# A change to a kernel

A Trainium2 kernel in Tile. Each change is traced through the code before it is run; then its result is given, and at the end why.

## The inputs

From the reference program:

~~~python
D_MODEL = 1024
BATCH = 1
SEQ = 128
DEPTH = 1
DEC_BATCH = 1
DEC_SEQ = 2048
PAST_LEN = 128
GRID_W = 64
N_MIXERS = 2
HGRN_EXPAND = 128
HGRN_HEADS = D_MODEL // HGRN_EXPAND
HGRN_DK = HGRN_EXPAND
HGRN_DV = D_MODEL // HGRN_HEADS
CHUNK = 32
N_HGRN = (DEPTH + N_MIXERS - 1) // N_MIXERS
N_CONV = DEPTH // N_MIXERS
CONV_W = 3
D_FF = 2816
N_MOD = 6
EPS = 1e-6
kernel_name = "hybrid_hgrn2_shortconv_dit_step"
_drawn_inputs = setup_inputs
def setup_inputs(seed: int = 0) -> dict:
    key = jax.random.key(seed)
    ks = jax.random.split(key, 22)
    hk = HGRN_HEADS * HGRN_DK
    hv = HGRN_HEADS * HGRN_DV
    def nrm(k, shape, scale):
        return jax.random.normal(k, shape, jnp.float32) * scale
    return {
        "x_prompt": nrm(ks[0], (BATCH, SEQ, D_MODEL), 1.0),
        "x_sample": nrm(ks[1], (DEC_BATCH, DEC_SEQ, D_MODEL), 1.0),
        "state_hgrn": nrm(ks[2], (DEC_BATCH, N_HGRN, 2, HGRN_HEADS, HGRN_DK, HGRN_DV), 0.5),
        "c": nrm(ks[3], (DEC_BATCH, D_MODEL), 1.0),
        "c_ctx": nrm(ks[4], (D_MODEL,), 1.0),
        "ada_w": nrm(ks[5], (DEPTH, D_MODEL, N_MOD * D_MODEL), 0.5 * D_MODEL ** -0.5),
        "ada_b": nrm(ks[6], (DEPTH, N_MOD * D_MODEL), 0.02),
        "norm_mix_w": 1.0 + nrm(ks[7], (DEPTH, D_MODEL), 0.05),
        "norm_ffn_w": 1.0 + nrm(ks[8], (DEPTH, D_MODEL), 0.05),
        "hgrn_w_in": nrm(ks[9], (N_HGRN, D_MODEL, 3 * hk + 2 * hv), D_MODEL ** -0.5),
        "hgrn_lower_bounds": nrm(ks[10], (2, N_HGRN + 1, hk), 0.1),
        "hgrn_gnorm_w": 1.0 + nrm(ks[11], (N_HGRN, HGRN_DV), 0.05),
        "hgrn_w_out": nrm(ks[12], (N_HGRN, hv, D_MODEL), hv ** -0.5),
        "sconv_w_in": nrm(ks[13], (N_CONV, D_MODEL, 3 * D_MODEL), D_MODEL ** -0.5),
        "sconv_conv_w": nrm(ks[14], (N_CONV, CONV_W, D_MODEL), CONV_W ** -0.5),
        "sconv_conv_b": nrm(ks[15], (N_CONV, D_MODEL), 0.01),
        "sconv_w_out": nrm(ks[16], (N_CONV, D_MODEL, D_MODEL), D_MODEL ** -0.5),
        "ffn_w_up": nrm(ks[17], (DEPTH, D_MODEL, 2 * D_FF), D_MODEL ** -0.5),
        "ffn_conv_w": nrm(ks[18], (DEPTH, CONV_W, D_FF), CONV_W ** -0.5),
        "ffn_conv_b": nrm(ks[19], (DEPTH, D_FF), 0.01),
        "ffn_w_down": nrm(ks[20], (DEPTH, D_FF, D_MODEL), D_FF ** -0.5),
        "final_norm_w": 1.0 + nrm(ks[21], (D_MODEL,), 0.05),
    }
def setup_inputs(seed=0):
    import zlib
    import numpy as np
    out = dict(_drawn_inputs(seed))
    spreads = {}
    factors = {'state_hgrn': 8.0, 'norm_ffn_w': 4.145, 'hgrn_gnorm_w': 5.545, 'ffn_conv_b': 26.512}
    for name, (base, spread) in spreads.items():
        noise = np.random.default_rng([zlib.crc32(name.encode()), seed]).standard_normal(out[name].shape)
        drawn = base * np.exp(spread * noise) if base else spread * noise
        out[name] = __import__('jax').numpy.asarray(drawn.astype(out[name].dtype))
    for name, factor in factors.items():
        out[name] = (out[name] * factor).astype(out[name].dtype)
    return out
~~~

## The kernel

This version passes the check below. Parts that the changes do not touch are left out, as marked.

~~~python
from contextlib import ExitStack
import concourse.bass as bass
import concourse.tile as tile
from concourse import mybir
from concourse.masks import make_identity
from concourse._compat import with_exitstack
F32 = mybir.dt.float32
F16 = mybir.dt.float16
U32 = mybir.dt.uint32
AF = mybir.ActivationFunctionType
ALU = mybir.AluOpType
PSUM = bass.MemoryType.PSUM
DRAM = bass.MemoryType.DRAM
P = 128
D = 1024
KT = D // P
HEADS = 8
NLAT = 2048
NCTX = 128
NTOK = NLAT + NCTX
NCB = 22
ROW = 64
# ... lines 23 to 25 left out
PIECES = [(0, 512), (512, 512), (1024, 512), (1536, 512), (2048, 128)]
CTX = 4
PV_ADAB = 0
PV_NM = 48
PV_NF = 56
PV_FW = 64
# ... lines 32 to 36 left out
PV_N = 209
# ... lines 38 to 53 left out
):
    nc = tc.nc
    V = nc.vector
    A = nc.scalar
    T = nc.tensor
    G = nc.gpsimd
    sb = ctx.enter_context(tc.tile_pool(name="sb", bufs=1))
    ps = ctx.enter_context(tc.tile_pool(name="ps", bufs=4, space=PSUM))
    dr = ctx.enter_context(tc.tile_pool(name="dr", bufs=1, space=DRAM))
    uid = [0]
    def tl(shape, dt, tag, bufs=1):
        uid[0] += 1
        return sb.tile(shape, dt, tag=tag, name=f"{tag}_{uid[0]}", bufs=bufs)
    def pt(shape, tag, dt=F32):
# ... lines 68 to 84 stand in the diff
    V.tensor_copy(I16, I32)
    ones = tl([P, P], F32, "ones")
    G.memset(ones, 1.0)
    mh = tl([P, 4], F32, "mh")
    G.memset(mh, -0.5)
    m32 = tl([P, 512], F32, "m32")
    G.memset(m32, 0.0)
    G.memset(m32.rearrange("p (b c) -> p b c", c=32)[:, :, 0:1], 1.0)
    mk = tl([P, 2, 64], F32, "mk")
    G.memset(mk, 1.0)
    for hf in range(2):
        sl = slice(64 * hf, 64 * hf + 64)
        G.affine_select(out=mk[sl, 0], in_=mk[sl, 0], compare_op=ALU.is_ge, fill=0.0,
                        base=0, pattern=[[1, 64]], channel_multiplier=-1)
        G.affine_select(out=mk[sl, 1], in_=mk[sl, 1], compare_op=ALU.is_ge, fill=0.0,
                        base=0, pattern=[[-1, 64]], channel_multiplier=1)
# ... lines 101 to 103 left out
    pv = tl([P, PV_N], F32, "pv")
    nc.sync.dma_start(pv, pvec)
    cst = tl([P, 2, KT], F32, "cst")
    lbx = tl([P, 2, 2, 8], F32, "lbx")
    lbv = pv[:, PV_LB : PV_LB + 32].rearrange("p (d i h) -> p d i h", d=2, i=2)
    lbm = tl([P, 2, 8], F32, "lbm")
    V.tensor_tensor(lbm, lbv[:, :, 0], lbv[:, :, 1], ALU.max)
    for i in range(2):
        V.tensor_tensor(lbx[:, :, i], lbv[:, :, i], lbm, ALU.subtract)
    A.activation(lbx, lbx, AF.Exp)
    V.tensor_tensor(lbm, lbx[:, :, 0], lbx[:, :, 1], ALU.add)
    V.reciprocal(lbm, lbm)
# ... lines 116 to 125 stand in the diff
    cws = tl([P, 66], F32, "cws")
    V.tensor_scalar_mul(cws, pv[:, PV_CW : PV_CW + 66], IWS)
    mod = tl([P, 48, 2], F32, "mod")
    def ada_add(j0, j1, acc):
        V.tensor_tensor(
            mod[:, j0:j1], acc,
            pv[:, PV_ADAB + j0 : PV_ADAB + j1].unsqueeze(2).to_broadcast([P, j1 - j0, 2]),
            ALU.add)
    def ada_first(chunk):
        pr = [pt([2, 512], "pj") for _ in range(2)]
        for k in range(KT):
            raw = rt([P, D], F32, "wp")
            nc.sync.dma_start(raw, ada01[chunk, k])
            for i in range(2):
                T.matmul(pr[i], cst[:, :, k], raw[:, i * 512 : (i + 1) * 512],
                         start=(k == 0), stop=(k == KT - 1))
        row = rt([2, D], F32, "wr")
        for i in range(2):
            A.activation(row[:, i * 512 : (i + 1) * 512], pr[i], AF.Copy)
        pc = pt([P, KT, 2], "sc")
        for k in range(KT):
            T.transpose(pc[:, k], row[:, k * P : (k + 1) * P], I32[:2, :2])
        ada_add(8 * chunk, 8 * chunk + 8, pc)
    def ada_one(j):
        raw = rt([P, D], F32, "wr")
        nc.sync.dma_start(raw, adaT[(j - 16) * P : (j - 15) * P, :])
        for s in range(2):
            junk = rt([P, D], F16, "og")
            V.scalar_tensor_tensor(junk, raw, 1.0, cs[s], ALU.mult, ALU.mult,
                                   accum_out=mod[:, j, s : s + 1])
    wmod = tl([P, 2, 8, 2], F32, "wmod")
    def norm_scale(i, col, chunk):
# ... lines 158 to 174 stand in the diff
        pr = pt([1, 512], "pj")
        for k in range(KT):
            sq = rt([P, 512], F32, tags[k % len(tags)])
            A.activation(sq[:, :n], xs[k][:, :n], AF.Square)
            T.matmul(pr[:, :n], ones[:, 0:1], sq[:, :n], start=(k == 0), stop=(k == KT - 1))
        row = rt([1, 512], F32, "og")
        A.activation(row[:, :n], pr[:, :n], AF.Copy)
        pss = pt([P, 4], "sc")
        for j in range(nb):
            T.matmul(pss[:, j : j + 1], row[:, j * P : (j + 1) * P], ones[0:1, 0:1],
                     start=True, stop=True)
        return pss
    def sumsq(xs, n, tags, eng):
        nb = n // P
        acc = rt([P, 512], F32, tags[2])
        A.activation(acc[:, :n], xs[0][:, :n], AF.Square)
        for k in range(1, KT):
            sq = rt([P, 512], F32, tags[k % 2])
            A.activation(sq[:, :n], xs[k][:, :n], AF.Square)
            eng.tensor_tensor(acc[:, :n], acc[:, :n], sq[:, :n], ALU.add)
        pss = pt([P, 4], "sc")
        for j in range(nb):
            T.matmul(pss[:, j : j + 1], acc[:, j * P : (j + 1) * P], ones[:, 0:1],
                     start=True, stop=True)
        return pss
    def modulated(xs, bc, n, i, chunk, s, alloc, ttag):
        hs = []
# ... lines 202 to 211 left out
    def load_w(src, dsthi, dstlo, scale=WS):
# ... lines 213 to 217 left out
        else:
            A.activation(dsthi, r3, AF.Identity, scale=scale)
        V.scalar_tensor_tensor(dstlo, r3, scale, dsthi, ALU.mult, ALU.subtract)
    def mm3(out, whl, hhl, n, first, last):
        T.matmul(out, whl[0], hhl[:, 0, :n], start=first, stop=False)
        T.matmul(out, whl[0], hhl[:, 1, :n], start=False, stop=False)
        T.matmul(out, whl[1], hhl[:, 0, :n], start=False, stop=last)
    H = {}
    XS = {}
    def load_x(p):
        t0, n = PIECES[p]
# ... lines 229 to 267 stand in the diff
        return t.rearrange("p (b h c) -> p b h c", h=2, c=64)
    def qtr(t):
        return t.rearrange("p (b h g c) -> p b h g c", h=2, g=2, c=32)
    PC = {}
    spill = {}
    WT = {}
    def head_weights(hd):
        wq = []
        for i in range(3):
            w = rt([P, 2, KT, P], F16, "wp")
            load_w(w_in[hd, i], w[:, 0], w[:, 1])
            wq.append(w)
        wvg = [rt([P, KT, 2 * P], F16, "wp") for _ in range(2)]
        for i in range(2):
            load_w(w_in[hd, 3 + i], wvg[0][:, :, i * P : (i + 1) * P],
                   wvg[1][:, :, i * P : (i + 1) * P])
        WT[hd] = (wq, wvg)
    def project_in(hd, p, part):
        t0, n = PIECES[p]
        nb = n // P
        hp = H[p]
        small = n != 512
        wq, wvg = WT[hd]
        st = PC.setdefault((hd, p), {})
        for i in ((0, 1), (2,))[part]:
            pj = pt([P, 512], "pj")
            for k in range(KT):
                mm3(pj[:, :n], (wq[i][:, 0, k], wq[i][:, 1, k]), hp[k], n, k == 0, k == KT - 1)
            if i == 0:
# ... lines 297 to 305 stand in the diff
        sg = tl([P, n], F32, "sgc", 2) if small else rt([P, 512], F32, "sg")
        for j0 in range(0, nb, 2):
            m = min(2, nb - j0)
            pj = pt([P, 2, 2, P], "pj")
            for jj in range(m):
                tok = slice((j0 + jj) * P, (j0 + jj + 1) * P)
                o = pj[:, :, jj, :]
                for k in range(KT):
                    T.matmul(o, hp[k][:, 0, tok], wvg[0][:, k], start=(k == 0), stop=False)
                    T.matmul(o, hp[k][:, 0, tok], wvg[1][:, k], start=False, stop=False)
                    T.matmul(o, hp[k][:, 1, tok], wvg[0][:, k], start=False, stop=(k == KT - 1))
            A.activation(vt[:, j0 * P : (j0 + m) * P].rearrange("p (b c) -> p b c", c=P),
                         pj[:, 0, :m], AF.Copy, scale=IWS)
            A.activation(sg[:, j0 * P : (j0 + m) * P].rearrange("p (b c) -> p b c", c=P),
# ... lines 320 to 344 stand in the diff
        D32 = W5[:, :, :, :, last]
        rD = tl([P, 2, 2, 2, 1], F32, "rD", 2)
        Dh = tl([P, 2, 2, 1], F32, "Dh", 2)
# ... lines 348 to 375 stand in the diff
        st = PC[hd, p]
        c = slice(u * nt, (u + 1) * nt)
        if u == 0:
            if p != CTX:
                st["op"] = rt([P, 512], F32, "op")
                st["qb"] = rt([P, 512], F32, "qb")
# ... lines 382 to 411 stand in the diff
                    cc_ = slice(j * P + 64 * hf, j * P + 64 * hf + 64)
# ... lines 413 to 426 stand in the diff
        for hf in range(2):
            sl = slice(64 * hf, 64 * hf + 64)
            V.tensor_tensor(Am[sl, :nb, hf], sel[sl, 0, :nb], sel[sl, 1, :nb], ALU.add)
# ... lines 430 to 466 stand in the diff
        n = nb * P
        st = PC[hd, p]
        op, sg = st["op"], st["sg"]
        ss = tl([P, 4], F32, "ss", 2)
        for j in range(nb):
            jk = tl([P, P], F32, "jk", 1)
            A.activation(jk, op[:, j * P : (j + 1) * P], AF.Square, accum_out=ss[:, j : j + 1])
        r = tl([P, 4], F32, "rs", 2)
        V.tensor_scalar(r[:, :nb], ss[:, :nb], 1.0 / P, EPS, ALU.mult, ALU.add)
        r2 = tl([P, 4], F32, "rs2", 2)
        G.tensor_tensor(r2[:, :nb], r[:, :nb], mh[:, :nb], ALU.pow)
        og = rt([P, 512], F32, "og")
        for j in range(nb):
            c = slice(j * P, (j + 1) * P)
            V.scalar_tensor_tensor(og[:, c], op[:, c], r2[:, j : j + 1], sg[:, c],
                                   ALU.mult, ALU.mult)
        o16 = rt([P, 2, 512], F16, "o16")
        A.activation(o16[:, 0, :n], og[:, :n], AF.Copy)
        V.tensor_tensor(o16[:, 1, :n], og[:, :n], o16[:, 0, :n], ALU.subtract)
        st["o16"] = o16
    def turn(hd, p):
        nb = PIECES[p][1] // P
        n = nb * P
        o16 = PC[hd, p]["o16"]
        pT = pt([P, 2, 512], "sc", F16)
        for i in range(2):
            for j in range(nb):
                c = slice(j * P, (j + 1) * P)
                T.transpose(pT[:, i, c], o16[:, i, c], I16)
        oT = rt([P, 2, 512], F16, "oT")
        A.activation(oT[:, :, :n], pT[:, :, :n], AF.Copy)
        sp = dr.tile([P, 2, n], F16, tag=f"sp{hd}_{p}", name=f"sp{hd}_{p}")
        nc.sync.dma_start(sp, oT[:, :, :n])
        spill[hd, p] = sp
    def back(hd, p):
        st = PC[hd, p]
        if p == CTX - 1:
            SB = rt([P, 4, P], F32, "SB")
            nc.sync.dma_start(SB[:, 3], state[1, hd])
            st["SB"] = SB
        SB, op, kvb, qb, D128 = st["SB"], st["op"], st["kvb"], st["qb"], st["D128b"]
        if p > 0:
            SBn = rt([P, 4, P], F32, "SB")
            PC[hd, p - 1]["SB"] = SBn
        for j in range(3, -1, -1):
            dst = SB[:, j - 1] if j > 0 else (SBn[:, 3] if p > 0 else None)
# ... lines 513 to 568 stand in the diff
    for i, chunk in enumerate((2, 5)):
        V.tensor_scalar_mul(g64[:, i], mod[:, 8 * chunk : 8 * chunk + 8], IWS)
    wo = []
    for m in range(KT):
        w = rt([P, 2, KT, P], F16, "wp")
        load_w(w_out[m], w[:, 0], w[:, 1], gw64)
        wo.append(w)
    X = {}
# ... lines 577 to 593 stand in the diff
        t0, n = PIECES[p]
        X[p] = []
        for m in range(KT):
            x = tl([P, 512], F32, "H", 32) if n == 512 else tl([P, n], F32, "Hc", 8)
            nc.sync.dma_start(x, xT[m * P : (m + 1) * P, t0 : t0 + n])
            X[p].append(x)
    def project(p, heads, ms=range(KT)):
        n = PIECES[p][1]
        s = int(p == CTX)
        for m in ms:
            pj = pt([P, 512], "pj")
            for k in heads:
                mm3(pj[:, :n], (wo[m][:, 0, k], wo[m][:, 1, k]), OG[p, k], n,
                    k == heads[0], k == heads[-1])
            x = X[p][m]
# ... lines 609 to 664 stand in the diff
        cbias = pv[:, PV_CB + cb : PV_CB + cb + 1]
        pa = pt([P, 512], "pj")
        pg = pt([P, 512], "pj")
        for pp, w in ((pa, wa), (pg, wg)):
            for k in range(KT):
# ... lines 670 to 676 stand in the diff
                               ALU.mult, ALU.add)
        V.scalar_tensor_tensor(y3[:, :, : row - 1], a3[:, :, 1:], w2, y3[:, :, : row - 1],
                               ALU.mult, ALU.add)
        A.activation(y[:, :n], y[:, :n], AF.Silu)
        V.scalar_tensor_tensor(y[:, :n], pg[:, :n], IWS, y[:, :n], ALU.mult, ALU.mult)
        u = rt([P, 2, 512], F16, utag)
# ... lines 683 to 688 stand in the diff
            wa = rt([P, 2, KT, P], F16, "wp")
            load_w(w_up[cb, 0], wa[:, 0], wa[:, 1])
            wg = rt([P, 2, KT, P], F16, "wp")
            load_w(w_up[cb, 1], wg[:, 0], wg[:, 1])
            ws.append((wa, wg))
        wd = []
        for cb in (c2, c2 + 1):
# ... lines 696 to 714 stand in the diff
    from concourse.bass_utils import run_bass_kernel_spmd as run
    g = {k: np.asarray(v) for k, v in inputs.items()}
    f = np.ascontiguousarray
    def cols(a):
        return a.reshape(-1, P).T
    xT = f(np.concatenate([g["x_sample"][0], g["x_prompt"][0]], axis=0).T)
    ada01 = f(g["ada_w"][0][:, : 2 * D].reshape(KT, P, 2, D).transpose(2, 0, 1, 3))
    adaT = f(g["ada_w"][0][:, 2 * D :].T)
    cc = f(np.concatenate([g["c"], g["c_ctx"][None]], axis=0))
# ... lines 724 to 733 left out
    state = f(g["state_hgrn"][0, 0])
# ... lines 735 to 738 left out
    args = {k: nc.dram_tensor(k, a.shape, mybir.dt.from_np(a.dtype), kind="ExternalInput").ap()
            for k, a in arrays.items()}
    for k, shape in outs.items():
        args[k] = nc.dram_tensor(k, shape, F32, kind="ExternalOutput").ap()
# ... lines 743 to 747 left out
~~~

## The check

Each version is built for the chip and then run in the instruction-level simulator with its race detector on. The run must end, and the outputs must be finite and agree with the reference within bounds. A version can fail by a data race, a semaphore race, a deadlock, NaN or inf, wrong values, a read of memory that it has not written, or a refusal by the build. The simulator fills memory that was never written with NaN and refuses most reads of bytes that still belong to an earlier tile. Tile gives a tile its slot at its first write; tiles of one tag take their slots in the order in which the code first writes them, while other ready work may be reordered; a deadlock over slots is found when the kernel is built.

## Change 1, to the kernel above

~~~diff
--- before.py
+++ after.py
@@ -68,17 +68,29 @@
         uid[0] += 1
         return ps.tile(shape, dt, tag=tag, name=f"{tag}_{uid[0]}", bufs=4)
     BUFS = {
-        "q": 2, "f": 4, "v": 2, "k": 1, "W": 1, "V": 1, "qh": 1, "kh": 1, "ks": 1, "kT": 1,
+        "q": 2, "f": 2, "v": 2, "k": 1, "W": 1, "V": 1, "qh": 1, "kh": 1, "kT": 1,
         "SB": 2, "og": 1, "o16": 1, "oT": 1,
         "op": 5, "qb": 4, "kvb": 4, "sg": 5,
-        "qi": 2, "qx": 1, "kx": 1, "Am": 2, "SF": 3,
+        "q3": 2, "k3": 1, "qx": 1, "Am": 2, "SF": 3,
         "wp": 8, "wr": 2,
     }
     def rt(shape, dt, tag):
         return tl(shape, dt, tag, BUFS[tag])
-    EV = ["q", "q", "f", "f", "f", "f", "v", "v"]
-    OD = ["k", "W", "V", "qh", "kh", "ks", "kT", "op"]
     LV = ["op", "qb", "kvb", "sg"]
+    def eight(group, shape, dt):
+        if group == "lv":
+            return lambda k: rt(shape, dt, LV[k % 4])
+        tags = {"even": ["q", "q", "v", "v", "f", None, "f", None],
+                "odd": ["k", "W", "V", "qh", "kh", "kT", "k3", "op"]}[group]
+        pair = []
+        def get(k):
+            if tags[k] is None:
+                return pair[-1][:, 1]
+            if tags[k] == "f":
+                pair.append(rt([P, 2] + shape[1:], dt, "f"))
+                return pair[-1][:, 0]
+            return rt(shape, dt, tags[k])
+        return get
     I32 = tl([P, P], F32, "I32")
     make_identity(nc, I32)
     I16 = tl([P, P], F16, "I16")
@@ -116,10 +128,8 @@
     V.tensor_tensor(lbm, lbm, lbx[:, :, 0], ALU.mult)
     c0 = tl([P, 2, 8], F32, "c0")
     c1 = tl([P, 2, 8], F32, "c1")
-    c1n = tl([P, 2, 8], F32, "c1n")
     V.tensor_scalar(c0, lbm, 0.5, 0.5, ALU.mult, ALU.add)
     V.tensor_scalar(c1, lbm, -0.5, 0.5, ALU.mult, ALU.add)
-    V.tensor_scalar(c1n, lbm, 0.5, -0.5, ALU.mult, ALU.add)
     A.activation(cst, pv[:, PV_C : PV_C + 16].rearrange("p (s k) -> p s k", s=2), AF.Silu)
     gw64 = tl([P, 1], F32, "gw64")
     V.tensor_scalar_mul(gw64, pv[:, PV_GN : PV_GN + 1], WS)
@@ -158,17 +168,18 @@
         V.scalar_tensor_tensor(
             wmod[:, i], mod[:, 8 * chunk : 8 * chunk + 8], 1.0,
             pv[:, col : col + 8].unsqueeze(2).to_broadcast([P, 8, 2]), ALU.add, ALU.mult)
-    def rstd_bc(pss, n):
+    def rstd_bc(pss, n, tag):
         nb = n // P
         r = tl([P, 4], F32, "rs", 2)
         V.tensor_scalar(r[:, :nb], pss[:, :nb], 1.0 / D, EPS, ALU.mult, ALU.add)
         r2 = tl([P, 4], F32, "rs2", 2)
         G.tensor_tensor(r2[:, :nb], r[:, :nb], mh[:, :nb], ALU.pow)
+        dg = rt([P, 4, P], F32, tag)
+        V.tensor_tensor(dg[:, :nb], I32.unsqueeze(1).to_broadcast([P, nb, P]),
+                        r2[:, :nb].unsqueeze(2).to_broadcast([P, nb, P]), ALU.mult)
         bc = pt([P, 512], "sc")
         for j in range(nb):
-            dg = tl([P, P], F32, "dg", 1)
-            V.tensor_scalar_mul(dg, I32, r2[:, j : j + 1])
-            T.matmul(bc[:, j * P : (j + 1) * P], ones, dg, start=True, stop=True)
+            T.matmul(bc[:, j * P : (j + 1) * P], ones, dg[:, j], start=True, stop=True)
         return bc
     def sumsq_pe(xs, n, tags):
         nb = n // P
@@ -229,39 +240,23 @@
         XS[p] = []
         if p == CTX:
             xc = rt([P, KT, n], F32, "wr")
+            get = lambda k: xc[:, k]
+        else:
+            get = eight(("even", "odd", "lv", "lv")[p], [P, 512], F32)
         for k in range(KT):
-            if p == CTX:
-                x = xc[:, k]
-            else:
-                x = rt([P, 512], F32, (EV, OD, LV + LV, LV + LV)[p][k])
+            x = get(k)
             nc.sync.dma_start(x[:, :n], xT[k * P : (k + 1) * P, t0 : t0 + n])
             XS[p].append(x)
     def norm1(p, pss):
         n = PIECES[p][1]
-        bc = rstd_bc(pss, n)
+        bc = rstd_bc(pss, n, "o16")
         def alloc(k):
             if n == 512:
                 return tl([P, 2, 512], F16, "H", 32)
             return tl([P, 2, n], F16, "Hc", 8)
         H[p] = modulated(XS[p], bc, n, 0, 0, int(p == CTX), alloc, ["SB"])
     SQ = ["o16", "oT", "og", "SB"]
-    load_x(0)
-    ps0 = sumsq_pe(XS[0], 512, SQ)
-    ada_first(1)
-    ada_first(0)
-    norm_scale(0, PV_NM, 1)
-    load_x(1)
-    norm1(0, ps0)
     SQ3 = ["o16", "oT", "og"]
-    norm1(1, sumsq(XS[1], 512, SQ3, V))
-    load_x(2)
-    load_x(CTX)
-    cs = []
-    for s in range(2):
-        t = rt([P, D], F32, "wp")
-        nc.sync.dma_start(t, cc[s : s + 1, :].partition_broadcast(P))
-        A.activation(t, t, AF.Silu)
-        cs.append(t)
     def blk(t):
         return t.rearrange("p (b h c) -> p b h c", h=2, c=32)
     def half(t):
@@ -297,9 +292,13 @@
                 st["q"] = tl([P, n], F32, "qc", 1) if small else rt([P, 512], F32, "q")
                 A.activation(st["q"], pj[:, :n], AF.Silu, scale=IWS)
             else:
-                ft = tl([P, n], F32, "fc", 2) if small else rt([P, 512], F32, "f")
+                d = i - 1
+                if d == 0:
+                    st["f"] = tl([P, 2, n], F32, "fc", 1) if small else rt([P, 2, 512], F32, "f")
+                ft = st["f"][:, d]
                 A.activation(ft, pj[:, :n], AF.Tanh, scale=0.5 * IWS)
-                st["f", i - 1] = ft
+                A.activation(ft, ft, AF.Identity, bias=c0[:, d, hd : hd + 1],
+                             scale=c1[:, d, hd : hd + 1])
         if part == 0:
             return
         vt = tl([P, n], F32, "vc", 1) if small else rt([P, 512], F32, "v")
@@ -320,25 +319,20 @@
                          pj[:, 1, :m], AF.Silu, scale=IWS)
         st["v"] = vt
         st["sg"] = sg
-    def direction(hd, nb, d, qt, th, tiles):
+    def direction(nb, d, qt, f, k_, W, Vs, qh, kh, D128):
         n = nb * P
         a = d
         b = 1 - d
-        k_, W, Vs, qh, kh, ks, qi, qx, kx, D128 = tiles
-        V.tensor_scalar(k_, th, c1n[:, d, hd : hd + 1], c1[:, d, hd : hd + 1],
-                        ALU.mult, ALU.add)
-        V.tensor_scalar(th, th, c1[:, d, hd : hd + 1], c0[:, d, hd : hd + 1],
-                        ALU.mult, ALU.add)
         if d == 0:
-            V.tensor_tensor_scan(W, m32[:, :n], th, 1.0, ALU.max, ALU.mult)
+            V.tensor_tensor_scan(W, m32[:, :n], f, 1.0, ALU.max, ALU.mult)
             V.memset(Vs[:, n - 1 : n], 1.0)
-            V.tensor_tensor_scan(Vs[:, : n - 1][:, ::-1], th[:, 1:n][:, ::-1],
+            V.tensor_tensor_scan(Vs[:, : n - 1][:, ::-1], f[:, 1:n][:, ::-1],
                                  m32[:, 1:n], 1.0, ALU.mult, ALU.max)
             last = 31
         else:
-            V.tensor_tensor_scan(W[:, ::-1], m32[:, :n], th[:, ::-1], 1.0, ALU.max, ALU.mult)
+            V.tensor_tensor_scan(W[:, ::-1], m32[:, :n], f[:, ::-1], 1.0, ALU.max, ALU.mult)
             V.memset(Vs[:, 0:1], 1.0)
-            V.tensor_tensor_scan(Vs[:, 1:n], th[:, : n - 1], m32[:, 1:n], 1.0,
+            V.tensor_tensor_scan(Vs[:, 1:n], f[:, : n - 1], m32[:, 1:n], 1.0,
                                  ALU.mult, ALU.max)
             last = 0
         W5 = qtr(W)
@@ -348,28 +342,10 @@
         V.reciprocal(rD[:, :nb, :, :, 0], D32)
         V.tensor_tensor(Dh[:, :nb, :, 0], D32[:, :, :, 0], D32[:, :, :, 1], ALU.mult)
         V.tensor_tensor(D128, Dh[:, :nb, 0], Dh[:, :nb, 1], ALU.mult)
-        ha, hb = a, b
-        q5, k5, V5 = qtr(qt), qtr(k_), qtr(Vs)
-        qh5, kh5 = qtr(qh), qtr(kh)
-        qi5, ks5 = qtr(qi), qtr(ks)
-        qx4 = qx.rearrange("p b (g c) -> p b g c", g=2)
-        kx4 = kx.rearrange("p b (g c) -> p b g c", g=2)
-        def bc32(t, h, g):
-            return t[:, :nb, h, g].to_broadcast([P, nb, 32])
-        DW = W5[:, :, :, :, last : last + 1]
         V.tensor_tensor(blk(qh)[:, :, b], blk(qt)[:, :, b], blk(W)[:, :, b], ALU.mult)
         V.tensor_tensor(blk(kh)[:, :, a], blk(k_)[:, :, a], blk(Vs)[:, :, a], ALU.mult)
-        for h, dst in ((ha, qi5[:, :, ha]), (hb, qx4)):
-            V.tensor_tensor(dst[:, :, a], q5[:, :, h, a], W5[:, :, h, a], ALU.mult)
-            V.tensor_tensor(dst[:, :, b], qh5[:, :, h, b], bc32(DW, h, a), ALU.mult)
-            V.tensor_tensor(qh5[:, :, h, a], dst[:, :, a], bc32(rD, h, a), ALU.mult)
-        for h, dst in ((hb, ks5[:, :, hb]), (ha, kx4)):
-            V.tensor_tensor(dst[:, :, b], k5[:, :, h, b], V5[:, :, h, b], ALU.mult)
-            V.tensor_tensor(dst[:, :, a], kh5[:, :, h, a], bc32(DW, h, b), ALU.mult)
-            V.tensor_tensor(kh5[:, :, h, b], dst[:, :, b], bc32(rD, h, b), ALU.mult)
-        V.tensor_tensor(half(qi)[:, :, hb], qx, Dh[:, :nb, ha].to_broadcast([P, nb, 64]), ALU.mult)
-        V.tensor_tensor(half(ks)[:, :, ha], kx, Dh[:, :nb, hb].to_broadcast([P, nb, 64]), ALU.mult)
-    def unit(hd, p, u):
+        return W5, W5[:, :, :, :, last : last + 1], rD, Dh
+    def unit1(hd, p, u):
         t0, n = PIECES[p]
         nb = min(2, n // P)
         nt = nb * P
@@ -382,30 +358,58 @@
                 st["kvb"] = rt([P, 512], F32, "kvb")
             else:
                 st["op"] = tl([P, n], F32, "opc", 2)
-                st["qb"] = rt([P, 256], F32, "qi")
+                st["qb"] = tl([P, n], F32, "qbc", 1)
             st["D128b"] = tl([P, 4, 1], F32, "D128b", 6)
-        if p == 0 and u == 0:
-            S0 = rt([P, 2, P], F32, "SF")
-            nc.sync.dma_start(S0[:, 0], state[0, hd])
-            st["SF"] = S0
-        vt = st["v"][:, c]
         k_ = rt([P, 2, 256], F32, "k")
         W = rt([P, 2, 256], F32, "W")
         Vs = rt([P, 2, 256], F32, "V")
         qh = rt([P, 2, 256], F32, "qh")
         kh = rt([P, 2, 256], F32, "kh")
-        ks = rt([P, 2, 256], F32, "ks")
-        qx = rt([P, 2, 2, 64], F32, "qx")
-        kx = rt([P, 2, 2, 64], F32, "kx")
-        qif = rt([P, 256], F32, "qi")
-        D128f = tl([P, 2, 1], F32, "D128f", 2)
+        q3 = rt([P, 2, 3, 64], F32, "q3")
+        k3 = rt([P, 2, 2, 3, 64], F32, "k3")
+        qx = rt([P, 2, 64], F32, "qx")
+        D128f = tl([P, 2, 1], F32, "D128f", 3)
+        st["u", u] = {"q3": q3, "D128f": D128f}
+        qt = st["q"][:, c]
+        f = st["f"][:, :, c]
+        V.tensor_scalar(k_[:, :, :nt], f, -1.0, 1.0, ALU.mult, ALU.add)
+        for d in range(2):
+            a = d
+            b = 1 - d
+            ha, hb = a, b
+            D128 = D128f[:, :nb] if d == 0 else st["D128b"][:, u * nb : (u + 1) * nb]
+            kd, Wd, Vd, qhd, khd = (t[:, d, :nt] for t in (k_, W, Vs, qh, kh))
+            W5, DW, rD, Dh = direction(nb, d, qt, f[:, d], kd, Wd, Vd, qhd, khd, D128)
+            q5, k5, V5, qh5, kh5 = qtr(qt), qtr(kd), qtr(Vd), qtr(qhd), qtr(khd)
+            kk = k3[:, d, :nb].rearrange("p b h (g c) -> p b h g c", g=2)
+            k64 = kk[:, :, 2:0:-1] if d == 0 else kk[:, :, 1::-1]
+            def bc32(t, g):
+                return t[:, :nb, :, g].to_broadcast([P, nb, 2, 32])
+            V.tensor_tensor(k64[:, :, :, b], k5[:, :, :, b], V5[:, :, :, b], ALU.mult)
+            V.tensor_tensor(k64[:, :, :, a], kh5[:, :, :, a], bc32(DW, b), ALU.mult)
+            V.tensor_tensor(kh5[:, :, :, b], k64[:, :, :, b], bc32(rD, b), ALU.mult)
+            V.tensor_tensor(k3[:, d, :nb, 2 * d], k3[:, d, :nb, 2 - 2 * d],
+                            Dh[:, :nb, hb].to_broadcast([P, nb, 64]), ALU.mult)
+            if d == 0:
+                q64 = q3[:, :nb].rearrange("p b h (g c) -> p b h g c", g=2)[:, :, 1::-1]
+                V.tensor_tensor(q64[:, :, :, a], q5[:, :, :, a], W5[:, :, :, a], ALU.mult)
+                V.tensor_tensor(q64[:, :, :, b], qh5[:, :, :, b], bc32(DW, a), ALU.mult)
+                V.tensor_tensor(qh5[:, :, :, a], q64[:, :, :, a], bc32(rD, a), ALU.mult)
+                V.tensor_tensor(q3[:, :nb, 2], q3[:, :nb, 0],
+                                Dh[:, :nb, ha].to_broadcast([P, nb, 64]), ALU.mult)
+            else:
+                qb = st["qb"][:, c]
+                qb5 = qtr(qb)
+                qx4 = qx[:, :nb].rearrange("p b (g c) -> p b g c", g=2)
+                for h, dst in ((ha, qb5[:, :, ha]), (hb, qx4)):
+                    V.tensor_tensor(dst[:, :, a], q5[:, :, h, a], W5[:, :, h, a], ALU.mult)
+                    V.tensor_tensor(dst[:, :, b], qh5[:, :, h, b],
+                                    DW[:, :, h, a].to_broadcast([P, nb, 32]), ALU.mult)
+                    V.tensor_tensor(qh5[:, :, h, a], dst[:, :, a],
+                                    rD[:, :nb, h, a].to_broadcast([P, nb, 32]), ALU.mult)
+                V.tensor_tensor(half(qb)[:, :, hb], qx[:, :nb],
+                                Dh[:, :nb, ha].to_broadcast([P, nb, 64]), ALU.mult)
         tsc = pt([P, 3, 2, 64], "sc")
-        for d in range(2):
-            qi = qif[:, :nt] if d == 0 else st["qb"][:, c]
-            D128 = D128f[:, :nb] if d == 0 else st["D128b"][:, u * nb : (u + 1) * nb]
-            direction(hd, nb, d, st["q"][:, c], st["f", d][:, c],
-                      (k_[:, d, :nt], W[:, d, :nt], Vs[:, d, :nt], qh[:, d, :nt], kh[:, d, :nt],
-                       ks[:, d, :nt], qi, qx[:, d, :nb], kx[:, d, :nb], D128))
         for d in range(2):
             for j in range(nb):
                 for hf in range(2):
@@ -413,14 +417,13 @@
                     T.matmul(tsc[64 * hf : 64 * hf + 64, d, j], kh[:, d, cc_], qh[:, d, cc_],
                              start=True, stop=True)
         for j in range(nb):
-            for d in range(2):
-                T.matmul(tsc[64 * d : 64 * d + 64, 2, j], kx[:, d, j], qx[:, d, j],
-                         start=True, stop=True)
+            T.matmul(tsc[0:64, 2, j], k3[:, 0, j, 2], q3[:, j, 0], start=True, stop=True)
+            T.matmul(tsc[64:128, 2, j], k3[:, 1, j, 0], qx[:, j], start=True, stop=True)
         pk = pt([P, 2, 256], "sc")
         for d in range(2):
             for j in range(nb):
-                cc_ = slice(j * P, (j + 1) * P)
-                T.transpose(pk[:, d, cc_], ks[:, d, cc_], I32)
+                ks = k3[:, d, j, d : d + 2].rearrange("p h c -> p (h c)")
+                T.transpose(pk[:, d, j * P : (j + 1) * P], ks, I32)
         V.copy_predicated(sel[:, :, :nb], mku.unsqueeze(2).to_broadcast([P, 2, nb, 64]),
                           tsc[:, :2, :nb])
         Am = rt([P, 2, 2, 64], F32, "Am")
@@ -430,37 +433,59 @@
             A.activation(Am[sl, :nb, 1 - hf], tsc[sl, 2, :nb], AF.Copy)
         kT = rt([P, 2, 256], F32, "kT")
         A.activation(kT[:, :, :nt], pk[:, :, :nt], AF.Copy)
+        st["u", u].update(Am=Am, kT=kT)
+    def unit2(hd, p, u):
+        t0, n = PIECES[p]
+        nb = min(2, n // P)
+        nt = nb * P
+        st = PC[hd, p]
+        un = st["u", u]
+        c = slice(u * nt, (u + 1) * nt)
+        if p == 0 and u == 0:
+            S0 = rt([P, 2, P], F32, "SF")
+            nc.sync.dma_start(S0[:, 0], state[0, hd])
+            st["SF"] = S0
+        vt = st["v"][:, c]
         pkv = pt([P, 2, 256], "sc")
         for d in range(2):
             for j in range(nb):
                 cc_ = slice(j * P, (j + 1) * P)
-                T.matmul(pkv[:, d, cc_], kT[:, d, cc_], vt[:, cc_], start=True, stop=True)
+                T.matmul(pkv[:, d, cc_], un["kT"][:, d, cc_], vt[:, cc_], start=True, stop=True)
         if p == CTX:
             so = tl([P, 2, P], F32, "so", 1)
             A.activation(so, pkv[:, :, :P], AF.Copy)
             nc.sync.dma_start(st_out[:, hd].rearrange("d p c -> p d c"), so)
-        else:
-            A.activation(st["kvb"][:, c], pkv[:, 1], AF.Copy)
-            SF = st["SF"]
-            fin = p == CTX - 1 and u == 1
-            if not fin:
-                Sn = rt([P, 2, P], F32, "SF")
-                if u == 0:
-                    st["SF"] = Sn
-                else:
-                    PC[hd, p + 1]["SF"] = Sn
-            V.scalar_tensor_tensor(SF[:, 1], SF[:, 0], D128f[:, 0], pkv[:, 0, :P],
+            return
+        A.activation(st["kvb"][:, c], pkv[:, 1], AF.Copy)
+        SF = un["SF"] = st["SF"]
+        D128f = un["D128f"]
+        fin = p == CTX - 1 and u == 1
+        if not fin:
+            Sn = rt([P, 2, P], F32, "SF")
+            if u == 0:
+                st["SF"] = Sn
+            else:
+                PC[hd, p + 1]["SF"] = Sn
+        V.scalar_tensor_tensor(SF[:, 1], SF[:, 0], D128f[:, 0], pkv[:, 0, :P], ALU.mult, ALU.add)
+        if not fin:
+            V.scalar_tensor_tensor(Sn[:, 0], SF[:, 1], D128f[:, 1], pkv[:, 0, P:],
                                    ALU.mult, ALU.add)
-            if not fin:
-                V.scalar_tensor_tensor(Sn[:, 0], SF[:, 1], D128f[:, 1], pkv[:, 0, P:],
-                                       ALU.mult, ALU.add)
+    def unit3(hd, p, u):
+        t0, n = PIECES[p]
+        nb = min(2, n // P)
+        nt = nb * P
+        st = PC[hd, p]
+        un = st["u", u]
+        c = slice(u * nt, (u + 1) * nt)
+        vt = st["v"][:, c]
         po = pt([P, 256], "sc")
         for j in range(nb):
             cc_ = slice(j * P, (j + 1) * P)
-            T.matmul(po[:, cc_], Am[:, j].rearrange("p h c -> p (h c)"), vt[:, cc_],
+            T.matmul(po[:, cc_], un["Am"][:, j].rearrange("p h c -> p (h c)"), vt[:, cc_],
                      start=True, stop=(p == CTX))
             if p != CTX:
-                T.matmul(po[:, cc_], qif[:, cc_], SF[:, j], start=False, stop=True)
+                T.matmul(po[:, cc_], un["q3"][:, j, 1:3].rearrange("p h c -> p (h c)"), un["SF"][:, j],
+                         start=False, stop=True)
         A.activation(st["op"][:, c], po[:, :nt], AF.Copy)
     def norm_gate(hd, p):
         nb = PIECES[p][1] // P
@@ -513,56 +538,87 @@
             if dst is not None:
                 V.scalar_tensor_tensor(dst, SB[:, j], D128[:, j], kvb[:, j * P : (j + 1) * P],
                                        ALU.mult, ALU.add)
+    def back_out(hd, p):
+        st = PC[hd, p]
+        op, qb, SB = st["op"], st["qb"], st["SB"]
         po = pt([P, 512], "sc")
         for j in range(3, -1, -1):
             c = slice(j * P, (j + 1) * P)
             T.matmul(po[:, c], qb[:, c], SB[:, j], start=True, stop=True)
         V.tensor_tensor(op, po, op, ALU.add)
         norm_gate(hd, p)
-    def steps(hd):
-        pv_ = hd - 1
-        U = lambda h, p, u: (lambda: unit(h, p, u))
-        B = lambda h, p: (lambda: back(h, p))
-        N = lambda h, p: (lambda: norm_gate(h, p))
-        TU = lambda h, p: (lambda: turn(h, p))
-        out = {
-            (0, 0): [U(pv_, 3, 0)],
-            (0, 1): [U(pv_, 3, 1), U(pv_, CTX, 0)],
-            (1, 0): [B(pv_, 3), U(hd, 0, 0)],
-            (1, 1): [TU(pv_, 3), B(pv_, 2), U(hd, 0, 1)],
-            (2, 0): [TU(pv_, 2), B(pv_, 1), U(hd, 1, 0)],
-            (2, 1): [TU(pv_, 1), B(pv_, 0), U(hd, 1, 1)],
-            (3, 0): [TU(pv_, 0), N(pv_, CTX), U(hd, 2, 0)],
-            (3, 1): [TU(pv_, CTX), U(hd, 2, 1)],
-        }
-        if hd == 0:
-            for key in ((0, 0), (0, 1)):
-                out[key] = []
-            for key in ((1, 0), (1, 1), (2, 0), (2, 1), (3, 0), (3, 1)):
-                out[key] = out[key][-1:]
-        return out
+    def scan_steps(hd):
+        u1 = lambda p, u: (unit1, hd, p, u)
+        u2 = lambda p, u: (unit2, hd, p, u)
+        u3 = lambda p, u: (unit3, hd, p, u)
+        bk = lambda p: (back, hd, p)
+        bo = lambda p: (back_out, hd, p)
+        tu = lambda p: (turn, hd, p)
+        return [
+            ([], []),
+            ([], []),
+            ([], [u1(0, 0)]),
+            ([u2(0, 0)], [u1(0, 1)]),
+            ([u3(0, 0), u2(0, 1)], [u1(1, 0)]),
+            ([u3(0, 1), u2(1, 0)], [u1(1, 1)]),
+            ([u3(1, 0), u2(1, 1)], [u1(2, 0)]),
+            ([u3(1, 1), u2(2, 0)], [u1(2, 1)]),
+            ([u3(2, 0), u2(2, 1)], [u1(3, 0)]),
+            ([u3(2, 1), u2(3, 0)], [u1(3, 1)]),
+            ([u3(3, 0), u2(3, 1), bk(3)], [u1(CTX, 0)]),
+            ([u3(3, 1), u2(CTX, 0), bo(3), bk(2)], []),
+            ([u3(CTX, 0), tu(3), bo(2), bk(1)], [(norm_gate, hd, CTX)]),
+            ([tu(2), bo(1), bk(0)], []),
+            ([tu(1), bo(0), tu(CTX)], []),
+            ([tu(0)], []),
+        ]
+    NSEG = 8
+    before = {}
+    after = {}
+    for hd in range(HEADS):
+        for i, (x, y) in enumerate(scan_steps(hd)):
+            before.setdefault(hd * NSEG + i, []).extend(x)
+            after.setdefault(hd * NSEG + i, []).extend(y)
+    def run(items):
+        for f, *args in items:
+            f(*args)
     nada = [16]
+    load_x(0)
+    ps0 = sumsq_pe(XS[0], 512, SQ3 + ["SB"])
+    ada_first(1)
+    ada_first(0)
+    norm_scale(0, PV_NM, 1)
+    load_x(1)
+    norm1(0, ps0)
     head_weights(0)
+    norm1(1, sumsq(XS[1], 512, SQ3, V))
+    load_x(2)
+    load_x(CTX)
+    cs = []
+    for s in range(2):
+        t = rt([P, D], F32, "wp")
+        nc.sync.dma_start(t, cc[s : s + 1, :].partition_broadcast(P))
+        A.activation(t, t, AF.Silu)
+        cs.append(t)
     for hd in range(HEADS):
-        after = steps(hd)
         for p in range(CTX):
             if hd == 0 and p > 0:
                 norm1(p + 1, sumsq(XS[p + 1], PIECES[p + 1][1], SQ3, V))
                 if p == 1:
                     load_x(3)
             for part in range(2):
+                i = hd * NSEG + 2 * p + part
+                run(before[i])
                 project_in(hd, p, part)
-                if (p, part) == (3, 0) and hd + 1 < HEADS:
-                    pass
-                for f in after[p, part]:
-                    f()
+                if (p, part) == (3, 1):
+                    project_in(hd, CTX, 0)
+                    project_in(hd, CTX, 1)
+                    if hd + 1 < HEADS:
+                        head_weights(hd + 1)
+                run(after[i])
                 if hd > 0 and nada[0] < 48:
                     ada_one(nada[0])
                     nada[0] += 1
-        project_in(hd, CTX, 0)
-        project_in(hd, CTX, 1)
-        if hd + 1 < HEADS:
-            head_weights(hd + 1)
     ada_add(16, 48, mod[:, 16:48])
     norm_scale(1, PV_NF, 4)
     g64 = tl([P, 2, 8, 2], F32, "g64")
@@ -577,17 +633,19 @@
     H2 = {}
     OG = {}
     hc = []
-    def load_og(p, heads, tags):
+    def load_og(p, heads, group):
         n = PIECES[p][1]
+        if p == CTX:
+            ogc = rt([P, HEADS, 2, n], F16, "wr")
+            get = lambda k: ogc[:, k]
+        elif group is None:
+            get = lambda k: tl([P, 2, 512], F16, "H", 32)
+        elif len(heads) == 1:
+            get = lambda k: rt([P, 2, 512], F16, group)
+        else:
+            get = eight(group, [P, 2, 512], F16)
         for k in heads:
-            if p == CTX:
-                if k == 0:
-                    OG[p, -1] = rt([P, HEADS, 2, n], F16, "wr")
-                t = OG[p, -1][:, k]
-            elif tags is None:
-                t = tl([P, 2, 512], F16, "H", 32)
-            else:
-                t = rt([P, 2, 512], F16, tags[k])
+            t = get(k)
             nc.sync.dma_start(t, spill[k, p])
             OG[p, k] = t
     def load_res(p):
@@ -609,56 +667,52 @@
             V.scalar_tensor_tensor(x, pj[:, :n], g64[:, 0, m, s : s + 1], x, ALU.mult, ALU.add)
     EARLY = list(range(HEADS - 1))
     LATE = [HEADS - 1]
-    hd = HEADS - 1
-    tail = [
-        lambda: unit(hd, 3, 0),
-        lambda: (unit(hd, 3, 1), unit(hd, CTX, 0)),
-        lambda: back(hd, 3),
-        lambda: (turn(hd, 3), back(hd, 2)),
-        lambda: (turn(hd, 2), back(hd, 1)),
-        lambda: (turn(hd, 1), back(hd, 0)),
-        lambda: (turn(hd, 0), norm_gate(hd, CTX)),
-        lambda: turn(hd, CTX),
-    ]
+    step = HEADS * NSEG
     for p in (0, 1):
         load_og(p, EARLY, None)
         load_res(p)
         for i in range(4):
+            run(before.get(step, []))
             project(p, EARLY, (2 * i, 2 * i + 1))
-            tail[4 * p + i]()
+            run(after.get(step, []))
+            step += 1
+    assert step > max(before)
     def norm2(p):
         n = PIECES[p][1]
         s = int(p == CTX)
-        bc = rstd_bc(sumsq(X[p], n, ["og", "o16", "oT"], G), n)
-        def alloc(k):
-            if p < 2:
-                return rt([P, 2, 512], F16, LV[k % 4])
-            if p < CTX:
-                return rt([P, 2, 512], F16, (EV if p == 2 else OD)[k])
-            if k % 2 == 0:
-                hc.append(rt([P, 2, 2, n], F16, "qi" if k < 4 else "Am"))
-            return hc[-1][:, k % 2]
+        bc = rstd_bc(sumsq(X[p], n, SQ3, V), n, "o16")
+        if p < CTX:
+            alloc = eight(("lv", "lv", "even", "odd")[p], [P, 2, 512], F16)
+        else:
+            hs = [rt([P, 2, 2, n], F16, t) for t in ("q3", "q3", "Am", "Am")]
+            alloc = lambda k: hs[k // 2][:, k % 2]
         H2[p] = modulated(X[p], bc, n, 1, 3, s, alloc, ["SB"])
-    for p in range(len(PIECES)):
-        if p < 2:
-            load_og(p, LATE, EV if p == 0 else OD)
-            project(p, LATE)
-        else:
-            load_og(p, EARLY + LATE, EV if p == 2 else OD)
-            load_res(p)
-            project(p, EARLY + LATE)
-        norm2(p)
-    def final_norm(p):
-        t0, n = PIECES[p]
-        bc = rstd_bc(sumsq(X[p], n, ["op", "qb", "kvb"], G), n)
+    for p in (0, 1):
+        load_og(p, LATE, ("q", "k")[p])
+        project(p, LATE)
+    load_og(2, EARLY + LATE, "even")
+    load_res(2)
+    project(2, EARLY + LATE)
+    norm2(0)
+    load_og(3, EARLY + LATE, "odd")
+    load_res(3)
+    project(3, EARLY + LATE)
+    norm2(1)
+    load_og(CTX, EARLY + LATE, None)
+    load_res(CTX)
+    project(CTX, EARLY + LATE)
+    norm2(2)
+    def final_norm(p, c, n):
+        t0 = PIECES[p][0] + c
+        xs = [x[:, c : c + n] for x in X[p]]
+        bc = rstd_bc(sumsq(xs, n, ["op", "qb", "kvb"], V), n, "qb")
         for m in range(KT):
             y = rt([P, 512], F32, LV[m % 4])
-            V.scalar_tensor_tensor(y[:, :n], X[p][m], pv[:, PV_FW + m : PV_FW + m + 1],
+            V.scalar_tensor_tensor(y[:, :n], xs[m], pv[:, PV_FW + m : PV_FW + m + 1],
                                    bc[:, :n], ALU.mult, ALU.mult)
             nc.sync.dma_start(yT[m * P : (m + 1) * P, t0 : t0 + n], y[:, :n])
-    def up(cb, p, wa, wg, utag):
-        n = PIECES[p][1]
-        hp = H2[p]
+    def up(cb, p, c, n, wa, wg, utag):
+        hp = [h[:, :, c : c + n] for h in H2[p]]
         w0 = cws[:, cb : cb + 1]
         w1 = cws[:, 22 + cb : 23 + cb]
         w2 = cws[:, 44 + cb : 45 + cb]
@@ -670,7 +724,7 @@
                 mm3(pp[:, :n], (w[:, 0, k], w[:, 1, k]), hp[k], n, k == 0, k == KT - 1)
         y = rt([P, 512], F32, "SB")
         A.activation(y[:, :n], pa[:, :n], AF.Identity, bias=cbias, scale=w1)
-        row = ROW if n == 512 else n
+        row = ROW if p != CTX else n
         y3 = y[:, :n].rearrange("p (r c) -> p r c", c=row)
         a3 = pa[:, :n].rearrange("p (r c) -> p r c", c=row)
         V.scalar_tensor_tensor(y3[:, :, 1:], a3[:, :, : row - 1], w0, y3[:, :, 1:],
@@ -683,6 +737,16 @@
         A.activation(u[:, 0, :n], y[:, :n], AF.Copy)
         V.tensor_tensor(u[:, 1, :n], y[:, :n], u[:, 0, :n], ALU.subtract)
         return u
+    def down(wd, us, p, c, n):
+        s = int(p == CTX)
+        for m in range(KT):
+            pd = pt([P, 512], "sc")
+            for i in range(2):
+                mm3(pd[:, :n], (wd[i][:, 0, m], wd[i][:, 1, m]), us[i], n, i == 0, i == 1)
+            x = X[p][m][:, c : c + n]
+            V.scalar_tensor_tensor(x, pd[:, :n], g64[:, 1, m, s : s + 1], x, ALU.mult, ALU.add)
+    late = []
+    num = 0
     for c2 in range(0, NCB, 2):
         ws = []
         for cb in (c2, c2 + 1):
@@ -696,19 +760,25 @@
             w = rt([P, 2, KT, P], F16, "wp")
             load_w(w_down[cb], w[:, 0], w[:, 1])
             wd.append(w)
-        for p, (t0, n) in enumerate(PIECES):
-            s = int(p == CTX)
-            us = [up(c2 + i, p, ws[i][0], ws[i][1], (("o16", "oT"), ("og", "sg"))[i][p % 2])
-                  for i in range(2)]
-            for m in range(KT):
-                pd = pt([P, 512], "sc")
-                for i in range(2):
-                    mm3(pd[:, :n], (wd[i][:, 0, m], wd[i][:, 1, m]), us[i], n, i == 0, i == 1)
-                x = X[p][m]
-                V.scalar_tensor_tensor(x, pd[:, :n], g64[:, 1, m, s : s + 1], x,
-                                       ALU.mult, ALU.add)
+        if c2 < NCB - 2:
+            order = [(p, 0, n) for p, (t0, n) in enumerate(PIECES)]
+        else:
+            order = [(0, 0, 512), (1, 0, 512), (2, 0, 512), (CTX, 0, NCTX), (3, 0, 256),
+                     (3, 256, 256)]
+        for p, c, n in order:
+            us = [up(c2, p, c, n, ws[0][0], ws[0][1], ("o16", "oT")[num % 2])]
+            for f in late:
+                f()
+            late = []
+            us.append(up(c2 + 1, p, c, n, ws[1][0], ws[1][1], ("og", "sg")[num % 2]))
+            num += 1
+            if c2 == 0 and p < 2:
+                norm2(p + 3)
+            late.append(lambda wd=wd, us=us, p=p, c=c, n=n: down(wd, us, p, c, n))
             if c2 == NCB - 2:
-                final_norm(p)
+                late.append(lambda p=p, c=c, n=n: final_norm(p, c, n))
+    for f in late:
+        f()
 def kernel(**inputs):
     import numpy as np
     import concourse.bacc as bacc
~~~

### Trace

1. The hunks, in order.
- Tags: `f` goes to 2 slots of [P,2,512], `ks`/`qi`/`kx` become `q3`/`k3`, `EV`/`OD` become `eight()`. `o16` stays at 1, `oT` at 1, `SB` at 2, `qb` at 4.
- `c1n` is removed. `rstd_bc` takes its diagonal from a named tag.
- `load_x`, `norm1` and the prologue order change.
- `project_in` keeps both directions in one `f` tile and applies the affine on ScalarE.
- `direction` is cut down. `unit` is split into `unit1`, `unit2`, `unit3`.
- `back` is split into `back` and `back_out`. `steps` becomes `scan_steps`, with `before`/`after` lists keyed by `hd * NSEG + i`.
- The tail, `load_og`, `norm2`, `final_norm`, `up` and `down` are re-sequenced.

2. Space. `f` was 4 × 2048 and is 2 × 4096 bytes. `ks` (2048) and `kx` (1024) leave and `k3` (3072) enters. `qi` 2 × 1024 becomes `q3` 2 × 1536. `qx` halves from 1024 to 512, `dg` (512) leaves and `qbc` (512) enters. Growth is near zero.

3. Is k correct without `c1n`? Formerly k = c1 − c1·th, f = c0 + c1·th, with c0 = 0.5+0.5l and c1 = 0.5−0.5l, so c0 + c1 = 1 and 1 − f = c1 − c1·th. `V.tensor_scalar(k_[:, :, :nt], f, -1.0, 1.0, ALU.mult, ALU.add)` gives the same value. The affine `bias=c0[...]`, `scale=c1[...]` uses [P,1] operands; the Trainium skill's ScalarE page states out = func(scale·in + bias). Equal.

4. Does `k3` have all its blocks written? For d=0, `kk[:, :, 2:0:-1]` writes slot 2 for h=0 and slot 1 for h=1; then slot 0 = slot 2 × Dh of hb=1. The transpose takes slots 0:2, that is (h=0 scaled, h=1), and the cross product takes slot 2, the h=0 block. For d=1, `1::-1` writes slot 1 (h=0) and slot 0 (h=1), then slot 2 = slot 0 × Dh[0]; the transpose takes 1:3. Every slot is written before its read.

5. Does `q3` agree? `q64` is `1::-1`: h=0 lands in slot 1, h=1 in slot 0. Slot 2 = slot 0 × Dh[0]. `unit3` uses `1:3` = (h=0, h=1 scaled), and the cross matmul uses slot 0 = h=1 unscaled. This matches the old `qi` and `qx`.

6. Slots over the pipelined segments, head hd at local segments 0 to 15, the next head offset by 8. `q`: written at 2p, last read by `u1(p,1)` after 2p+3, reused at 2p+4. `v`: written at 2p+1, last read by `u3(p,1)` before 2p+5, whose segment writes the next one. Both fit in 2 slots.

7. Does `qb` with 4 slots lock? The next head's `u1(0,0)` stands after segment 10, a fifth `qb`, while `bo(3)` stands before segment 11. `tsc` of that `u1` takes an `sc` slot by its d=0 matmul, and `pk` a second. Two `sc` slots stay free, which serve `po` of `u3(3,1)`, `pkv` of `u2(CTX,0)` and `po` of `bo(3)`. None of these needs the new `qb`. `bo(3)` releases the old one, so this place proceeds.

8. `kT` (1 slot) at the same spot: the new `kT` waits for `u2(CTX,0)`, which uses one of those free `sc` slots and the older `kT`. `Am` (2 slots) waits for `u3(3,1)`, likewise free to run.

9. `SB` with 2 slots: `bk(3)` takes `SB(3)` and `SB(2)`. `bk(2)` needs a third and follows `bo(3)` in segment 11, which releases `SB(3)`. The same holds for `bk(1)` after `bo(2)`. This fits.

10. `o16` has one slot. `norm_gate` always takes it: `o16 = rt([P, 2, 512], F16, "o16")`, for CTX as well. Its last reader is `turn`: `T.transpose(pT[:, i, c], o16[:, i, c], I16)`. The code order of writers W and readers R from segment 11 on:
- 11: `bo(3)` gives W(3).
- 12 before: `tu(3)` gives R(3), `bo(2)` gives W(2).
- 12 after: `(norm_gate, hd, CTX)` gives W(CTX).
- 13 before: `tu(2)` gives R(2), `bo(1)` gives W(1).
- 14 before: `tu(1)` gives R(1), `bo(0)` gives W(0), `tu(CTX)` gives R(CTX).
- 15 before: `tu(0)` gives R(0).

11. W(CTX) before R(2): is that a lock? W(CTX) waits for `tu(2)`, which needs only W(2) and a `pT` slot from `sc`. Other ready work may be moved forward, so `tu(2)` can run first. This alone is not fatal.

12. W(1) is different. Tiles of tag `o16` are first written in code order 3, 2, CTX, 1, 0. With one slot, W(1) needs the CTX tile released, that is R(CTX) in `tu(CTX)`. That turn writes `pT = pt([P, 2, 512], "sc", F16)`. In tag `sc` the `pT` of `tu(1)` and the `po` of `bo(0)` come earlier in code than the `pT` of `tu(CTX)`. So `tu(CTX)` cannot first write its `pT` until `tu(1)` has first written its own, and that write is a transpose that reads the `o16` of p=1, produced by W(1).

13. The cycle: W(1) waits for R(CTX); R(CTX) waits for `tu(1)`'s first `pT` write by `sc` order; that write waits for W(1). More `sc` buffers would not matter, since it is an order within the tag. Can another route release CTX's `o16`? `tu(CTX)` is the only reader and appears once, at the end of the triple `[tu(1), bo(0), tu(CTX)]`. Tag `oT` (1 slot) has the same order.

14. Does the old order have this? There `TU(pv_, 0)` preceded `N(pv_, CTX)` and `TU(pv_, CTX)` followed it, so each write had its reader before the next write. The new lists broke that alternation. Head 0 reaches it at global segments 12 to 14.

15. The remaining places, briefly. `norm2(CTX)` takes `q3`, `q3`, `Am`, `Am` of 1024 bytes each, within slots of 1536 and 1024. `assert step > max(before)`: max is 56 + 15 = 71 and step ends at 72, so it holds. `down` deferred in `late` reads `ws`-independent tiles `wd` and `us`, bound by default arguments.

16. Weighing: the arithmetic in steps 3 to 5 holds and no operand refusal shows in the printed lines. The `o16` cycle is fixed by code order for every head and exists on every schedule, so it should be found when the kernel is built, ahead of any run. The forecast is a deadlock over slots.

Verdict before the run: it deadlocks (chance of passing: 4 in 100).

### Result

The version deadlocked.

~~~text
DeadlockException: Deadlock detected!
Tile Hc_3008_17219 (needed by I-17220, InstDMACopy from kernel.py::656) is waiting for a slot of tag 'Hc' of pool 'sb' (bufs=8); all of that tag's slots are held by Hc_329_1567, Hc_331_1572, Hc_333_1577, Hc_335_1582, Hc_337_1587, Hc_339_1592, Hc_341_1597, Hc_343_1602.
Tile wr_723_3948 (needed by I-3949, InstDMACopy from kernel.py::225) is waiting for a slot of tag 'wr' of pool 'sb' (bufs=2); all of that tag's slots are held by wr_656_3469, wr_701_3671.
Tile o16_630_3242 (needed by I-3243, InstActivation from kernel.py::509) is waiting for a slot of tag 'o16' of pool 'sb' (bufs=1); all of that tag's slots are held by o16_594_3117.
Tile og_657_3471 (needed by I-3472, InstTensorScalarPtr from kernel.py::164) is waiting for a slot of tag 'og' of pool 'sb' (bufs=1); all of that tag's slots are held by og_629_3237.
Tile q3_689_3601 (needed by I-3620, InstTensorTensor from kernel.py::395) is waiting for a slot of tag 'q3' of pool 'sb' (bufs=2); all of that tag's slots are held by q3_604_3129, q3_644_3399.
Tile W_733_3973 (needed by I-3982, InstTensorScalarPtr from kernel.py::327) is waiting for a slot of tag 'W' of pool 'sb' (bufs=1); all of that tag's slots are held by W_685_3597.
Tile kh_736_3976 (needed by I-3991, InstTensorTensor from kernel.py::346) is waiting for a slot of tag 'kh' of pool 'sb' (bufs=1); all of that tag's slots are held by kh_688_3600.
Tile k3_738_3978 (needed by I-3992, InstTensorTensor from kernel.py::388) is waiting for a slot of tag 'k3' of pool 'sb' (bufs=1); all of that tag's slots are held by k3_690_3602.
Tile V_765_4129 (needed by I-4138, InstMemset from kernel.py::328) is waiting for a slot of tag 'V' of pool 'sb' (bufs=1); all of that tag's slots are held by V_734_3974.
Tile k_763_4127 (needed by I-4136, InstTensorScalarPtr from kernel.py::375) is waiting for a slot of tag 'k' of pool 'sb' (bufs=1); all of that tag's slots are held by k_732_3972.
[cut]
~~~

## Trying a fix

Steps 10 to 13 found it: `o16_594`, holding the one `o16` slot, is the CTX tile, and `o16_630` is W(1) from `bo(1)`. The message is cut. The same slip recurs at `norm2(p + 3)`: its `sumsq` needs `og` and `o16`, held until the deferred `down`, whose `pd` follows `pss` in `sc`.

~~~diff
--- before.py
+++ after.py
@@ -568,8 +568,8 @@
             ([u3(3, 0), u2(3, 1), bk(3)], [u1(CTX, 0)]),
             ([u3(3, 1), u2(CTX, 0), bo(3), bk(2)], []),
-            ([u3(CTX, 0), tu(3), bo(2), bk(1)], [(norm_gate, hd, CTX)]),
+            ([u3(CTX, 0), tu(3), bo(2), bk(1)], []),
             ([tu(2), bo(1), bk(0)], []),
-            ([tu(1), bo(0), tu(CTX)], []),
-            ([tu(0)], []),
+            ([tu(1), bo(0)], []),
+            ([tu(0), (norm_gate, hd, CTX)], [tu(CTX)]),
         ]
     NSEG = 8
@@ -773,7 +773,10 @@
             us.append(up(c2 + 1, p, c, n, ws[1][0], ws[1][1], ("og", "sg")[num % 2]))
             num += 1
+            late.append(lambda wd=wd, us=us, p=p, c=c, n=n: down(wd, us, p, c, n))
             if c2 == 0 and p < 2:
+                for f in late:
+                    f()
+                late = []
                 norm2(p + 3)
-            late.append(lambda wd=wd, us=us, p=p, c=c, n=n: down(wd, us, p, c, n))
             if c2 == NCB - 2:
                 late.append(lambda p=p, c=c, n=n: final_norm(p, c, n))
~~~

Every `o16` write now has its `turn` before the next write, and `down` releases `og` and `o16` before `norm2(3)` and `norm2(CTX)`. No tile is added. `sgc` and `opc` have two slots each, enough for the later CTX gate, and the last segment stays 71. Crossing `late` work needs eight `wp` tiles, exactly the count. The remaining risk is code the first lock hid: the tail, the split last piece, or a wrong value. Chance of passing: 82 in 100.

The patched version passed the check.

The pass confirms the reordered gate and turn. The last hunk was not tested alone, so the second lock rests on the code, and the patched version was not run on a chip. The patch cures the fault. It gives up the deferral of `down` for two pieces at `c2 == 0`; other tags for `norm2` would be another place. "`down` releases `og` and `o16`" holds for `norm2(3)`; before `norm2(CTX)` the flushed `down` frees `oT` and `sg`.

## Why change 1 failed

Tiles of one tag are first written in code order, by the check's rule, so in a one-slot tag each tile's last reader must not depend on a later tile of that tag. In the kernel before the change `TU(pv_, 0)` stood before `N(pv_, CTX)`, and in the FFN loop `down` ran at once for each piece, with every `norm2` before that loop. The same rule covers `norm2(p + 3)` after `us`: its `sumsq` must not wait for tiles whose reader, `down`, comes later in tag `sc`.

On a chip. The build stops while the instructions are being ordered, so no program exists and nothing reaches a chip.

The trace in hindsight. The forecast was right. Steps 10 to 13 decided it, and the message names the very slot.

Step 13 has one false phrase: "`tu(CTX)` is the only reader". `norm_gate` also reads `o16[:, 0, :n]` in its subtraction; `tu(CTX)` is the last reader, so the cycle stands.

The failing run bears out steps 7 and 8 for the first head change: the tile waits have reached segment 13 and beyond.

Step 15 passed over a second lock, which no run showed by itself. At `norm2(3)` the `acc` of `sumsq` takes `og`, held by `us` until the deferred `down`.

To carry over. When a schedule of steps is reordered around a one-slot tag, write its producers and last readers in code order; if two producers stand before the first one's reader, check whether another tag's order holds that reader behind the second. When a reader is deferred, check every later user of the tags it holds in the same way.
